# A change to a kernel

A Trainium2 kernel in Tile. Each change is traced through the code before it is run; then its result is given, and at the end why.

## The inputs

From the reference program:

~~~python
D_MODEL = 1024
BATCH = 1
SEQ = 256
DEPTH = 2
N_EVEN = (DEPTH + 1) // 2
N_ODD = DEPTH // 2
GROUP_WIDTH = D_MODEL // 2
RET_HEADS = 4
RET_HEAD_DIM = GROUP_WIDTH // RET_HEADS
RET_W = RET_HEADS * RET_HEAD_DIM
RET_THETA = 10000.0
DIFF_HEADS = 4
DIFF_HEAD_DIM = GROUP_WIDTH // (2 * DIFF_HEADS)
DIFF_V_DIM = 2 * DIFF_HEAD_DIM
DIFF_QK_W = 2 * DIFF_HEADS * DIFF_HEAD_DIM
DIFF_V_W = DIFF_HEADS * DIFF_V_DIM
ROPE_THETA = 500000.0
DIFF_ROT_DIM = DIFF_HEAD_DIM // 4
MLA_HEADS = 4
MLA_Q_RANK = 256
MLA_KV_RANK = 128
MLA_NOPE = 64
MLA_ROPE = 32
MLA_V = GROUP_WIDTH // MLA_HEADS
GLA_HEADS = 4
GLA_K_DIM = GROUP_WIDTH // 2 // GLA_HEADS
GLA_V_DIM = GROUP_WIDTH // GLA_HEADS
GLA_K_W = GLA_HEADS * GLA_K_DIM
GLA_V_W = GLA_HEADS * GLA_V_DIM
GLA_GATE_RANK = 16
GLA_TAU = 16.0
CHUNK = 64
Q_BLOCK = 128
N_GROUPS = 4
EXPERTS_PER_GROUP = 8
N_EXPERTS = N_GROUPS * EXPERTS_PER_GROUP
TOP_K_IN_GROUP = 2
D_EXPERT = 512
MOE_BLOCK = 128
ALPHA = (2.0 * DEPTH) ** 0.25
def setup_inputs(seed=0):
    out = dict(first_inputs(seed))
    for name, value in second_inputs(seed + 1).items():
        if name != "x":
            out[name + "_2"] = value
    return out
def setup_inputs(seed=0):
    import zlib
    import numpy as np
    out = dict(_drawn_inputs(seed))
    spreads = {}
    factors = {'ev_lk1': 6.237,
     'ev_lq2': 6.317,
     'ev_lk2': 2.933,
     'ev_subln': 8.0,
     'od_q_norm': 8.0,
     'od_w_uq': 3.669,
     'od_kv_norm': 8.0,
     'od_gla_w2_f': 4.565,
     'od_gla_w2_b': 4.024,
     'od_gla_norm': 8.0,
     'moe_b_grp': 8.0,
     'moe_b_exp': 8.0,
     'pool_scale_2': 8.0,
     'hgrn_norm_g_2': 8.0}
    for name, (base, spread) in spreads.items():
        noise = np.random.default_rng([zlib.crc32(name.encode()), seed]).standard_normal(out[name].shape)
        drawn = base * np.exp(spread * noise) if base else spread * noise
        out[name] = __import__('jax').numpy.asarray(drawn.astype(out[name].dtype))
    for name, factor in factors.items():
        out[name] = (out[name] * factor).astype(out[name].dtype)
    return out
~~~

## The kernel

This version passes the check below. Parts that the changes do not touch are left out, as marked.

~~~python
import math
from contextlib import ExitStack, contextmanager
import numpy as np
import concourse.bass as bass
import concourse.tile as tile
from concourse import mybir
F32 = mybir.dt.float32
F32R = mybir.dt.float32r
I32 = mybir.dt.int32
U32 = mybir.dt.uint32
AF = mybir.ActivationFunctionType
ALU = mybir.AluOpType
# ... lines 13 to 15 left out
P = 128
T = 256
D = 1024
KC = D // P
# ... lines 20 to 24 left out
EPS_RMS = 1e-6
NO_SYNC = mybir.DependencyInfo(mybir.DependencyClass.NoSync, mybir.DependencyReason.DATA)
QUARTERS = [(0, 0), (0, 1), (1, 0), (1, 1)]
HALVES = [(0, 0), (1, 0), (0, 1), (1, 1)]
class Net:
# ... lines 30 to 35 left out
        self.sb = pool("sb", 2)
        self.wk = pool("wk", 3)
        self.sm = pool("sm", 2)
        self.ps = pool("ps", 4, space=PSUM)
        self.acc = pool("acc", 1, space=PSUM)
# ... lines 41 to 44 left out
        self.seq, self.ahead, self.early, self.ready, self.last = [], [], [], [], {}
        self.turn, self.slots = 0, []
        self.pairs, self.late, self.ep = 0, [], None
    def constants(self):
# ... lines 49 to 61 left out
        self.half = self.cp.tile([P, 1], F32, name="half")
# ... lines 63 to 70 left out
    def phase(self, slots=""):
        with ExitStack() as es:
            pool = lambda name, bufs: es.enter_context(self.tc.tile_pool(name=self.nm(name), bufs=bufs, reuse_waits="tile"))
# ... lines 74 to 81 left out
        self.turn, self.slots = 0, []
    def nm(self, s):
        self.n += 1
        return f"{s}_{self.n}"
    def load(self, src):
        slots = self.slots or [(self.ring, "w")]
# ... lines 88 to 122 left out
    def split(self, src, n=2048, late=False):
        nc = self.nc
        hi = self.wk.tile([P, 2048], F32R, tag="wh", name=self.nm("wh"))
        lo = self.wk.tile([P, 2048], F32R, tag="wl", name=self.nm("wl"))
# ... lines 127 to 140 left out
        for _ in range(n):
# ... lines 142 to 177 left out
    def new_mT(self):
        return [self.wk.tile([P, KC, T], F32R, tag=t, name=self.nm("mT")) for t in ("wh", "wl")]
    def put_T(self, src, blk, k0, xT):
        nc = self.nc
        pt = self.ps.tile([P, 4, P], F32, tag="ps", name=self.nm("pt"))
# ... lines 183 to 197 left out
    def turned(self, out, src, j):
        self.nc.tensor.matmul(out, src, self.ident, is_transpose=True, start=j == 0, stop=False, skip_group_check=True)
    def residual(self, acc, xf, pieces=QUARTERS):
        for blk, h in pieces:
            for j in range(4):
                self.turned(acc[blk][h][:, j * P:j * P + P], xf[blk][h][:, j], j)
    def keep_busy(self, bank, n, any=None):
        bank = bank.rearrange("p a b -> p (a b)") if len(bank.shape) == 3 else bank
        for _ in range(n):
            self.nc.tensor.matmul(bank, self.zero, self.any if any is None else any, start=True, stop=True)
    def new_xf(self):
        return self.sb.tile([P, 4, P], F32, tag="xf", name=self.nm("xf"), bufs=4)
    def norm(self, acc, ln, parts, out=None, plan=None, order=QUARTERS, first=None, idle=0):
        nc, sm = self.nc, self.sm
        V, S, G = nc.vector, nc.scalar, nc.gpsimd
        z = [self.sb.tile([P, 2, 512], F32, tag="n", name=self.nm("n")) for _ in range(2)]
        gain, offset = ln if out is not None else (ln, self.offset[1])
        tile = lambda sh, name: sm.tile([P] + sh, F32, tag=name, name=self.nm(name))
        st, mv = ([tile(sh, n) for _ in range(2)] for sh, n in (([2, 6], "bn"), ([2], "mv")))
        rs = {}
        xf = [[None] * 2 for _ in range(2)]
        pts = {}
        def bn(blk, h):
            V.bn_stats(st[blk][:, h], acc[blk][h])
        def root(blk):
            V.bn_aggr(mv[blk], st[blk])
            rs[blk] = self.root(mv[blk][:, 1:2], EPS_LN / ALPHA ** 2)
        def gained(blk, h):
            V.scalar_tensor_tensor(z[blk][:, h], acc[blk][h], mv[blk][:, 0:1], gain[h], ALU.subtract, ALU.mult)
        def scaled(blk, h):
            S.activation(z[blk][:, h], z[blk][:, h], AF.Copy, scale=rs[blk])
        def last(blk, h):
            V.scalar_tensor_tensor(z[blk][:, h], z[blk][:, h], rs[blk], offset[:, h], ALU.mult, ALU.add)
            (S if h else nc.sync).dma_start(out[blk * P:(blk + 1) * P, h * 512:(h + 1) * 512], z[blk][:, h])
        def busy(blk, h, n):
            pts[blk, h] = self.bank([4, P])
            self.keep_busy(pts[blk, h], n)
        def turn(blk, h):
            if (blk, h) not in pts:
                pts[blk, h] = self.bank([4, P])
            for j in range(4):
                self.turned(pts[blk, h][:, j], z[blk][:, h, j * P:(j + 1) * P], j)
            nc.tensor.matmul(pts[blk, h], offset, self.pick[:, 4 * h:4 * h + 4].unsqueeze(2).to_broadcast([P, 4, P]),
                             start=False, stop=True, skip_group_check=True)
        def whole(blk, h, eng=S):
            xf[blk][h] = self.new_xf()
            return eng.copy(xf[blk][h], pts[blk, h]) if eng is S else V.tensor_copy(xf[blk][h], pts[blk, h])
        def hi(blk, h):
            S.copy(xT[0][:, 4 * h:4 * h + 4, blk * P:(blk + 1) * P], pts[blk, h])
        def lo(blk, h):
            dh, dl = (x[:, 4 * h:4 * h + 4, blk * P:(blk + 1) * P] for x in xT)
            return V.tensor_tensor(dl, pts[blk, h], dh.bitcast(F32), ALU.subtract)
        with self.tc.manual_schedule():
# ... lines 251 to 283 left out
            turn(0, 0)
            scaled(0, 1)
            turn(0, 1)
            if plan:
# ... lines 288 to 290 left out
                plan(xf, turn, whole)
# ... lines 292 to 297 left out
            for h in range(2):
                hi(0, h)
                lo(0, h)
# ... lines 301 to 306 left out
            turn(1, 0)
            turn(1, 1)
            for h in range(2):
                first(xT, 0, h, pairs[2], True)
            for h in range(2):
                hi(1, h)
                b = lo(1, h)
# ... lines 314 to 321 left out
    def ffn(self, pre, ln_i, out=None):
        with self.phase():
# ... lines 324 to 326 left out
            def first(x, blk, h, i, end):
                w0 = [t.rearrange("p (g k f) -> p g k f", g=2, k=KC) for t in self.ready[0]]
                for k in range(4 * h, 4 * h + 4):
                    nc.tensor.matmul(o0[blk], x[i // 2][:, k, blk * P:(blk + 1) * P], w0[i % 2][:, :, k], start=i == k == 0, stop=end and k == KC - 1)
            xf, (xh, _) = pre(first=first)
# ... lines 332 to 336 left out
            def do_down(c, hh, hl, pieces):
# ... lines 338 to 340 left out
                for blk, h in pieces:
                    s = slice((c % 2) * D + h * 512, (c % 2) * D + h * 512 + 512)
                    bs = slice(blk * P, (blk + 1) * P)
                    self.mm3(acc[blk][h], (hh[:, bs], hl[:, bs]), (dh[:, s], dl[:, s]), False, c == NFC - 1, skip_group_check=True)
# ... lines 345 to 347 left out
            def summed(h, bank):
                nc.vector.tensor_reduce(h, bank.rearrange("p i t -> p t i"), AX.X, ALU.add)
            def parted(h):
                hh = self.pb.tile([P, T], F32R, tag="hh", name=self.nm("hh"), bufs=KEPT)
                hl = self.pb.tile([P, T], F32R, tag="hl", name=self.nm("hl"), bufs=KEPT)
                two = nc.scalar.copy(hh, h), nc.vector.tensor_tensor(hl, h, hh.bitcast(F32), ALU.subtract)
# ... lines 354 to 364 left out
            for c in range(1, NFC):
                wh, wl = self.take()
# ... lines 367 to 369 left out
                for g, t in enumerate((sl, h)):
                    ps = self.ps.tile([P, 2, T], F32, tag="ps", name=self.nm("gu"))
                    for k in range(KC):
                        s = slice((g * KC + k) * P, (g * KC + k + 1) * P)
                        nc.tensor.matmul(ps, wh[:, s], x2[:, k], start=k == 0, stop=False, skip_group_check=True)
                        nc.tensor.matmul(ps[:, 0], wl[:, s], xh[:, k], start=False, stop=k == KC - 1, skip_group_check=True)
# ... lines 376 to 378 left out
                    if c == 1 and g == 0:
                        pt = self.bank([T])
                        for blk in range(2):
                            nc.tensor.transpose(pt[:, blk * P:(blk + 1) * P], h0[:, blk * P:(blk + 1) * P], self.ident)
                        done.append((0, *parted(pt)))
                nc.vector.scalar_tensor_tensor(h, sl, 0.5 / ALPHA, h, ALU.mult, ALU.mult)
                done.append((c, *parted(h)))
# ... lines 386 to 402 left out
    def router_weights(self, wr, br):
        nc = self.nc
        w = self.ep.tile([P, KC * 40], F32, tag="wr", name=self.nm("wr"), bufs=1)
        nc.sync.dma_start(w, wr)
        bb = self.ep.tile([P, 40], F32, tag="br", name=self.nm("br"), bufs=1)
        nc.sync.dma_start(bb, br.to_broadcast([P, 40]))
        return w, bb
    def router(self, w):
# ... lines 411 to 413 left out
        L, M, R, G = tile([40], "L"), tile([32], "M", F32R), tile([32], "R"), tile([32], "G")
        cnt = sm.tile([1, 32], F32, tag="r_cnt", name=self.nm("cnt"))
        b = {}
        def logits(xf, blk, h):
            if blk == h == 0:
                bank = self.acc.tile([P, 512], F32, tag="a00", name=self.nm("pl"))
                b["pl"] = bank[:, 0:80].rearrange("p (b e) -> p b e", b=2)
                b["pr"] = bank[:, 80:176].rearrange("p (b e) -> p b e", b=3)
            for k in range(4 * h, 4 * h + 4):
                nc.tensor.matmul(b["pl"][:, blk], xf[blk][h][:, k % 4], w[:, 40 * k:40 * k + 40], start=k == 0, stop=k == KC - 1)
# ... lines 424 to 430 left out
        def choose():
            nc.vector.tensor_tensor(L, b["pl"], bb.unsqueeze(1).to_broadcast([P, 2, 40]), ALU.add)
            b["gm"], gi = top(L[:, :, 0:8], "g")
            V = tile([32], "V")
            nc.vector.tensor_tensor(V, self.igrp.unsqueeze(1).to_broadcast([P, 2, 32]), gi[:, :, 0:1].to_broadcast([P, 2, 32]), ALU.not_equal)
            nc.vector.scalar_tensor_tensor(V, V, -3.0e38, L[:, :, 8:40], ALU.mult, ALU.add)
            b["em"], ei = top(V, "e")
# ... lines 438 to 455 left out
        def odds():
            gm, em = b["gm"], b["em"]
            d, ge = b["d"], b["ge"] = tile([1], "d"), tile([4], "ge")
            nc.vector.tensor_tensor(ge, L[:, :, 0:4], gm[:, :, 0:1].to_broadcast([P, 2, 4]), ALU.subtract)
            nc.vector.tensor_tensor(d, em[:, :, 1:2], em[:, :, 0:1], ALU.subtract)
# ... lines 461 to 484 left out
    def turn_x(self, xf, blk, h):
        pt = self.bank([512])
        for j in range(4):
            self.nc.tensor.transpose(pt[:, j * P:(j + 1) * P], xf[blk][h][:, j], self.ident)
        return pt.rearrange("p (q k) -> p k q", k=KC)
    def gather_mm(self, pg, S, xr, q, start, stop):
        per = pg.shape[1]
        for j in range(per):
            for i, v in enumerate(xr):
                for b in range(2):
                    self.nc.tensor.matmul(pg[:, j], v[:, b, q * per + j], S[:, b], start=start and j + i + b == 0,
                                          stop=stop and i == len(xr) - 1 and b == 1, skip_group_check=True)
    def gather_out(self, pg, xg, q):
        per = pg.shape[1]
        dst = xg[:, q * per:(q + 1) * per]
        if q % 2:
# ... lines 501 to 510 stand in the diff
        pt = self.ps.tile([P, 2 * P + n], F32, tag="ps", name=self.nm("pst"))
        for b in range(2):
            nc.tensor.transpose(pt[:, b * P:(b + 1) * P], S[:, b], self.ident)
        for b in range(2):
            nc.tensor.matmul(pt[:, 2 * P:2 * P + n], S[:, b], gcol[:, b], start=b == 0, stop=b == 1)
        maps = []
        for i in range(n):
            ST = self.pb.tile([P, 2, P], F32R, tag="ST", name=self.nm("ST"), bufs=3)
            gs = self.pb.tile([P, 1], F32, tag="gs", name=self.nm("gs"), bufs=3)
# ... lines 520 to 525 left out
            maps.append((ST, gs))
        return maps
    def expert_in(self, pu, i, xg, ws):
        for half, w in enumerate(ws):
            for k in range(4):
                for j in range(2):
                    self.nc.tensor.matmul(pu[64 * j:64 * j + 64, i], xg[:, 4 * half + k], w[k][:, 256 * j:256 * j + 256],
                                          start=half + k == 0, stop=half == 1 and k == 3)
    def expert_act(self, pu):
        nc = self.nc
        sl = self.pb.tile([P, 256], F32, tag="sl", name=self.nm("sl"), bufs=1)
        nc.scalar.activation(sl, pu[:, 0], AF.Silu)
        h = self.pb.tile([P, 256], F32, tag="h", name=self.nm("h"))
        return h, nc.vector.tensor_tensor(h, sl, pu[:, 1], ALU.mult)
    def expert_turn(self, h):
        nc = self.nc
        ph = self.ps.tile([P, 2, P], F32, tag="ps", name=self.nm("ph"))
        for c in range(2):
            nc.tensor.transpose(ph[:, c], h.rearrange("p (f c) -> p c f", c=2)[:, c], self.ident)
        hT = self.pb.tile([P, 2, P], F32, tag="hT", name=self.nm("hT"), bufs=1)
        nc.scalar.copy(hT, ph)
        return hT
    def expert_down(self, hT, wd, gs, plain=False):
        nc = self.nc
        py = self.ps.tile([P, 512], F32, tag="ps", name=self.nm("py"))
# ... lines 551 to 555 left out
        if plain:
            yh, yl = (self.pb.tile([P, 512], F32R, tag=f"y{i}", name=self.nm("y"), bufs=1) for i in range(2))
            nc.scalar.activation(yh, py, AF.Copy, scale=gs)
            nc.vector.scalar_tensor_tensor(yl, py, gs, yh.bitcast(F32), ALU.mult, ALU.subtract)
            return yh, yl
        ys = []
        for jj in range(2):
            r, o = (slice(64 * i, 64 * i + 64) for i in (jj, 1 - jj))
            y = self.pb.tile([P, 512], F32R, tag=f"y{jj}", name=self.nm("y"), bufs=1)
            nc.scalar.activation(y[r], py[r], AF.Copy, scale=gs[r])
            nc.vector.scalar_tensor_tensor(y[o], py[r], gs[r], y[r].bitcast(F32), ALU.mult, ALU.subtract)
            ys.append(y)
        return ys
    def combine(self, acc, ST, ys, which=QUARTERS):
        for b, j in which:
            self.nc.tensor.matmul(acc[b][j], ST[:, b], ys[j], start=False, stop=False, skip_group_check=True)
    def combine_last(self, acc, ST, y, b):
        for i, v in enumerate(y):
            for j in range(2):
                r = slice(64 * j, 64 * j + 64)
                self.nc.tensor.matmul(acc[b][j], ST[r, b], v[r], start=False, stop=i == 1, skip_group_check=True)
# ... lines 577 to 591 left out
    def parted_tiles(self, tag):
        if tag == "h":
            return [self.wk.tile([P, 2048], F32R, tag="wh", name=self.nm("w")).bitcast(F32)]
        if tag == "n":
            return [self.sb.tile([P, 2, 512], F32, tag="n", name=self.nm("w")).rearrange("p a b -> p (a b)") for _ in range(2)]
        return [self.new_xf().rearrange("p a b -> p (a b)") for _ in range(4)]
    def load_early(self, tiles, router, *w):
        if not self.early:
            self.routes = self.router_weights(*router)
        for c in tiles:
            t = [self.shared_tile()] if c == "e" else self.x_halves()
            for t in t:
                self.early.append(self.load_tiles(self.expert_stream(*w)[3][1 + len(self.early)], [t]))
    def share_tile(self, n):
        self.lasting = ExitStack()
        self.ep = self.lasting.enter_context(self.tc.tile_pool(name=self.nm("ep"), bufs=n, reuse_waits="tile"))
# ... lines 608 to 613 left out
    def moe(self, slots, pre, *a):
        with self.phase(slots):
            f = self._moe(pre, *a)
        self.free_tile()
        return f
    def _moe(self, pre, wg, wu, wd, ln_i):
        nc, tc = self.nc, self.tc
        E = wg.shape[0]
        vg, vu, vd, stream = self.expert_stream(wg, wu, wd)
        loaded, self.early = self.early, []
        self.turn = len(loaded)
        first = stream[0]
# ... lines 626 to 633 stand in the diff
                else:
# ... lines 635 to 641 stand in the diff
                nc.vector.tensor_tensor(S[:, b], self.iota1.unsqueeze(1).to_broadcast([P, 4, 64]),
                                        R[:, b, e0:e0 + 4].unsqueeze(2).to_broadcast([P, 4, 64]), ALU.is_equal)
            return S
        def xg_tile():
            t = self.wk.tile([P, 2048], F32R, tag="wh", name=self.nm("xg"))
# ... lines 647 to 666 stand in the diff
                turn(1, h)
            whole(1, 0)
            whole(1, 1, V)
            pt[0, 0] = self.turn_x(xf, 0, 0)
            logits(xf, 1, 0)
            logits(xf, 1, 1)
            raw(0, 0)
# ... lines 674 to 686 stand in the diff
            self.residual(acc, xf, QUARTERS[3:])
            count()
            xg = b0["xg"] = xg_tile()
            for g in range(2):
# ... lines 691 to 703 stand in the diff
            with tc.If(total > 0):
                ov = [self.sb.tile([P, 2, 512], F32, tag="n", name=self.nm("ov")) for _ in range(2)]
                for t in ov:
                    nc.vector.memset(t, 0.0)
                ow = self.wk.tile([P, 2048], F32R, tag="wh", name=self.nm("ow")).bitcast(F32)
                with tc.For_i(0, E, 1) as e:
                    n_e = nc.values_load(nbi[0:1, bass.ds(e, 1)], min_val=0, max_val=3)
                    with tc.For_i(0, n_e, 1) as b:
                        rb = self.pb.tile([P, 2], F32, tag="orb", name=self.nm("orb"))
                        bv = self.pb.tile([P, 1], F32, tag="obv", name=self.nm("obv"))
                        gc = self.pb.tile([P, 2, 1], F32, tag="ogc", name=self.nm("ogc"))
                        nc.vector.tensor_copy(rb, R[:, :, bass.ds(e, 1)])
                        nc.vector.tensor_copy(gc, G[:, :, bass.ds(e, 1)])
                        nc.vector.tensor_copy(bv, self.iota1[:, bass.ds(b, 1)])
                        nc.vector.tensor_scalar(bv, bv, 64.0, None, ALU.mult)
                        nc.vector.tensor_scalar(rb, rb, bv, None, ALU.subtract)
                        oS = self.pb.tile([P, 2, 2, 64], F32R, tag="S", name=self.nm("S"))
                        for i in range(2):
                            nc.vector.tensor_scalar(oS[:, i], self.iota1.unsqueeze(1).to_broadcast([P, 2, 64]), rb[:, i:i + 1], None, ALU.is_equal)
                        ox = self.pb.tile([P, KC, 64], F32, tag="y0", name=self.nm("oxg"), bufs=1)
                        self.gather(oS[:, :, 0], 64, xr, ox, 0)
                        (ST, gs), = self.slot_map(flat(oS).bitcast(F32), gc)
                        def again(v, k):
                            for i in range(2):
                                src = v[bass.ds(e, 1), :, 4 * i:4 * i + 4] if k == 4 else v[bass.ds(e, 1), i]
                                nc.scalar.dma_start(ow.rearrange("p (k f) -> p k f", k=k), src.rearrange("o p k f -> (o p) k f"))
                                yield self.quarters(ow)
                        pu = self.bank([2, 256])
                        for i, v in enumerate((vg, vu)):
                            self.expert_in(pu, i, ox, again(v, 4))
                        hT = self.expert_turn(self.expert_act(pu)[0])
                        y = self.expert_down(hT, again(vd, 2), gs)
                        for i in range(2):
                            for j in range(2):
                                po = self.bank([512])
                                nc.tensor.matmul(po, ST[:, i], y[j], start=True, stop=True)
                                nc.vector.tensor_tensor(ov[i][:, j], ov[i][:, j], po, ALU.add)
                for i in range(2):
                    for j in range(2):
                        nc.tensor.matmul(acc[i][j], self.ident, ov[i][:, j], start=False, stop=False, skip_group_check=True)
# ... lines 744 to 746 left out
        fetch(3)
        acc, R, S, xg, G, nbi = (b0[k] for k in ("acc", "R", "S", "xg", "G", "nbi"))
        nxt, pend = None, None
        for e in range(E):
            fetch(6 - len(loaded))
            ws = [loaded.pop(0) for _ in range(6)]
            if e == E - 1:
                self.slots = []
                self.prepare(True)
                ln = self.load_gain(ln_i)
            i = e % 4
            if i == 0 and nxt:
                S, xg = nxt
            x_e = xg[:, :, 64 * i:64 * i + 64]
            with tc.manual_schedule(engines={PE}):
                pu = self.bank([2, 256])
# ... lines 763 to 769 stand in the diff
                if i == 0:
                    nxt = (one_hot(e + 4, R), xg_tile()) if e + 4 < E else None
                if i % 2 == 0:
                    maps = self.slot_map(flat(S[:, :, i:i + 2]).bitcast(F32), G[:, :, e:e + 2], last)
# ... lines 774 to 787 stand in the diff
                hT = self.expert_turn(h)
                for f in then:
                    f()
                pend = ST, self.expert_down(hT, ws[4:6], gs, e == E - 1)
                if e == 0:
                    for f in end:
                        f()
        return lambda **k: self.norm(acc, ln, [lambda b=b: self.combine_last(acc, *pend, b) for b in range(2)], idle=12, **k)
# ... lines 796 to 798 left out
    def granule_tok(self, x, k0, outs, first, last, blks=(0, 1), w=None, **k):
        n = outs[0].shape[-1]
        wh, wl = w or self.take()
        for blk in blks:
            bs = slice(blk * P, (blk + 1) * P)
            for j in range(4):
                s = slice(j * n, (j + 1) * n)
                self.mm3(outs[blk], (x[0][:, k0 + j, bs], x[1][:, k0 + j, bs]), (wh[:, s], wl[:, s]),
                         first and j == 0, last and j == 3, **k)
    def granule_feat(self, x, k0, outs, first, last):
        wh, wl = self.take()
        for c in range(4):
            for j in range(4):
                s = slice(j * 512 + c * P, j * 512 + c * P + P)
                self.mm3(outs[c // 2][:, c % 2], (wh[:, s], wl[:, s]), (x[0][:, k0 + j], x[1][:, k0 + j]),
                         first and j == 0 and c % 2 == 0, last and j == 3, skip_group_check=True)
    def first_slab(self, pre, n=512, whole=False):
        self.pairs = 1
        o = [t[:, :n] for t in self.pair()]
        def first(x, blk, h, i, end, ks=range(4)):
            for k in () if h else ks:
                w = self.ready[k // 4][i % 2]
                j = k % 4 * n
                self.nc.tensor.matmul(o[blk], x[i // 2][:, k, blk * P:(blk + 1) * P], w[:, j:j + n], start=i == k == 0, stop=end and k == KC - 1)
        xf, x = pre(first=first)
        for _ in range(1 + whole):
# ... lines 825 to 838 left out
    def out_proj(self, mT, ks, acc, ends=None, late=True, both=False):
        skip = dict(skip_group_check=True)
# ... lines 841 to 854 left out
    def bank(self, shape):
        return self.ps.tile([P] + shape, F32, tag="ps", name=self.nm("ps"))
# ... lines 857 to 868 left out
    def mean_square_scale(self, z, heads, width, eps, center):
# ... lines 870 to 872 left out
        for blk in range(2):
            for h in range(heads):
                st = sm.tile([P, 6], F32, tag="mss", name=self.nm("mss"), bufs=4)
# ... lines 876 to 883 left out
    def softmax_parts(self, s, scale):
# ... lines 885 to 887 left out
        e = self.pb.tile([P, 2, T], F32, tag="sme", name=self.nm("sme"), bufs=4)
# ... lines 889 to 895 left out
    def transpose_p(self, p):
        nc = self.nc
        pt = self.bank([2, T])
# ... lines 899 to 904 left out
    def rope_tok(self, z, cs, heads, half, eng=None):
        eng = eng or self.nc.gpsimd
        t = self.pb.tile([P, 4, heads, half], F32, tag="rope", name=self.nm("rope"), bufs=1)
        for b in range(2):
            x1, x2 = z[:, b, :, 0:half], z[:, b, :, half:2 * half]
            c = cs[:, 0, b].unsqueeze(1).to_broadcast([P, heads, half])
            s = cs[:, 1, b].unsqueeze(1).to_broadcast([P, heads, half])
            t = self.pb.tile([P, 4, heads, half], F32, tag="rope", name=self.nm("rope"), bufs=1)
            for i, (u, v) in enumerate(((x1, c), (x2, s), (x2, c), (x1, s))):
                eng.tensor_tensor(t[:, i], u, v, ALU.mult)
            eng.tensor_tensor(x1, t[:, 0], t[:, 1], ALU.subtract)
# ... lines 916 to 920 left out
    def _mixer0(self, pre, ln_i, early=lambda t: None):
        nc, A = self.nc, self.A
        pb, p1 = self.pb, self.p1
        xf, x, o = self.first_slab(pre, whole=True)
        new = lambda sh, name: p1.tile([P] + sh, F32, name=self.nm(name))
        e = [self.shared_tile() for _ in range(2)]
# ... lines 927 to 937 left out
        decay = [new([2, T], "decay") for _ in range(4)]
# ... lines 939 to 943 left out
        def decays(last):
# ... lines 945 to 947 left out
            for h in range(4):
                t = pb.tile([P, 2, T], F32, tag="sme", name=self.nm("dtmp"), bufs=4)
# ... lines 950 to 956 left out
        def lam():
# ... lines 958 to 960 left out
            nc.gpsimd.tensor_tensor(nlam, ls[:, 1:2], ls[:, 0:1], ALU.subtract)
# ... lines 962 to 969 left out
        def turn(z, zT):
            for h2 in range(2):
                pt = self.bank([2, T])
# ... lines 973 to 979 left out
        def scores(h):
            e, r = [], []
            for i in range(2):
                rows = slice(64 * i, 64 * i + 64)
                s = self.bank([2, T])
# ... lines 985 to 987 left out
                e.append(ei)
                r.append(ri)
# ... lines 990 to 996 left out
        def values(p, v, o, h):
            if not o:
                o[0] = pb.tile([P, 2, 512], F32, tag="dqk", name=self.nm("o"))
            po = self.bank([2, P])
# ... lines 1001 to 1004 left out
        def diff_norm():
            o = od[0]
            _, rs = self.mean_square_scale([o[:, 0], o[:, 1]], 4, P, EPS_RMS, False)
# ... lines 1008 to 1012 left out
        def rotary(i, o2):
            cb = rot[:, 0].unsqueeze(1).to_broadcast([P, 2, T])
            sb = rot[:, 1].unsqueeze(1).to_broadcast([P, 2, T])
            for c2 in range(2):
                z = qk[:, i, 2 * c2:2 * c2 + 2]
                zs = o2[c2]
                zz = pb.tile([P, 2, T], F32, tag="sme", name=self.nm("zz"), bufs=4)
                nc.vector.tensor_tensor(zz[0:64], zs[64:128], sb[64:128], ALU.mult)
                nc.vector.tensor_tensor(zz[64:128], zs[0:64], sb[0:64], ALU.mult)
                nc.vector.tensor_tensor(z, zs, cb, ALU.mult)
                nc.gpsimd.tensor_tensor(z, z, zz, ALU.add)
        def ret_scores(h):
            st = self.bank([2, T])
            for sb in range(2):
                nc.tensor.matmul(st[:, sb], kT[:, h, sb * P:(sb + 1) * P], qT[:, h], start=True, stop=True)
            rT[h] = pb.tile([P, 2, T], F32, tag="sme", name=self.nm("rpT"), bufs=4)
            nc.vector.scalar_tensor_tensor(rT[h], st, float(RET_SCALE), decay[h], ALU.mult, ALU.mult)
        def ret_norm():
            o = ro[0]
            mean, rs = self.mean_square_scale([o[:, 0], o[:, 1]], 4, P, EPS_LN, True)
            for b in range(2):
                for h in range(4):
                    sl = o[:, b, h * P:(h + 1) * P]
                    nc.vector.tensor_scalar(sl, sl, mean[:, 4 * b + h:4 * b + h + 1], rs[:, 4 * b + h:4 * b + h + 1], ALU.subtract, ALU.mult)
# ... lines 1037 to 1040 left out
        zk = dqk(self.slab(x, [lam, lambda: turn(zq, dT[0])]))
        o = self.slab(x, [lambda: turn(zk, dT[1])])
# ... lines 1043 to 1061 left out
        acc = self.accs()
# ... lines 1063 to 1068 left out
    def decay_consts(self, dirs):
        t = []
        for d in range(dirs):
            t.append(self.p1.tile([P, 512], F32, name=self.nm("cum")))
# ... lines 1073 to 1076 left out
    def decay_sums(self, g, cum, rev):
        out = []
        for b in range(2):
            ps = self.bank([3, P])
            o = 128 * (1 - b)
            self.nc.tensor.matmul(ps, g[b], cum[:, o:o + 384], start=True, stop=True)
            out.append((ps[:, 0:1], ps[:, 1:3]) if b == 0 else (ps[:, 1:2], ps[:, 0:3:2]))
        return out
    def decay_factors(self, g, cum, qT, kT, rev, scale, most, lim):
        nc, pb = self.nc, self.pb
        sums = self.decay_sums(g, cum, rev)
        mid = pb.tile([P, T], F32, tag="mid", name=self.nm("mid"))
        e = pb.tile([P, 4, T], F32, tag="dfe", name=self.nm("dfe"), bufs=1)
# ... lines 1090 to 1102 left out
        lo, hi = (qT, kT) if rev else (kT, qT)
# ... lines 1104 to 1135 left out
        pt = self.ps.tile([1, P], F32, tag="ps", name=self.nm("dop"))
# ... lines 1137 to 1142 left out
    def decay_exact(self, n, g, cum, qT, kT, rev, scale, heads):
        nc, tc, pb = self.nc, self.tc, self.pb
# ... lines 1145 to 1148 left out
        SF = []
        for _ in heads:
            SF.append(pb.tile([P, 2, T], F32, tag="sme", name=self.nm("sf"), bufs=4))
# ... lines 1152 to 1183 left out
        for (_, PT), sf in zip(heads, SF):
# ... lines 1185 to 1189 left out
    def _mixer1(self, pre, ln_i, early=lambda t: None):
        nc, A = self.nc, self.A
        pb, p1 = self.pb, self.p1
# ... lines 1193 to 1234 left out
        def latents():
            _, rq = self.mean_square_scale([c[:, b, 0:256] for b in range(2)], 1, 256, EPS_RMS, False)
            _, rk = self.mean_square_scale([c[:, b, 256:384] for b in range(2)], 1, 128, EPS_RMS, False)
# ... lines 1238 to 1259 left out
        def turn(i, z):
# ... lines 1261 to 1325 left out
        acc = self.accs()
# ... lines 1327 to 1386 left out
    def _mixer2(self, pre, layer, ln_i):
        nc, A = self.nc, self.A
        pb, p1 = self.pb, self.p1
# ... lines 1390 to 1424 left out
        def gates(o2):
            for c2 in range(2):
                hs = slice(2 * c2, 2 * c2 + 2)
                z, out = o2[c2], lf[:, hs]
                t = pb.tile([P, 2, T], F32, tag="sme", name=self.nm("lsf"), bufs=4)
# ... lines 1430 to 1432 left out
                nc.vector.scalar_tensor_tensor(out, z, 0.0, t, ALU.min, ALU.subtract)
# ... lines 1434 to 1446 left out
        def turn_gates(b):
            pt = self.bank([512])
# ... lines 1449 to 1462 left out
        def means(gi):
            pp = self.bank([T])
            gs = slice(gi * P, (gi + 1) * P)
            nc.tensor.matmul(pp[:, 0:144], u[:, 0, gs], band[:, gi, 0:144], start=True, stop=False, skip_group_check=True)
            nc.tensor.matmul(pp[:, 128:256], u[:, 1, gs], band[:, gi, 144:272], start=False, stop=True, skip_group_check=True)
            pls[gi] = pb.tile([P, T], F32, tag="pl", name=self.nm("pl"))
            self.evac(pls[gi], pp, gi)
        def mapped(gi):
            py = self.bank([T])
            nc.tensor.matmul(py, pw[:, gi], pls[gi], start=True, stop=True)
            nc.scalar.activation(mT[0][:, gi], py, AF.Copy, scale=psc[:, gi:gi + 1])
            nc.vector.scalar_tensor_tensor(mT[1][:, gi], py, psc[:, gi:gi + 1], mT[0][:, gi].bitcast(F32), ALU.mult, ALU.subtract)
# ... lines 1475 to 1495 left out
        acc = self.accs()
        self.residual(acc, xf, QUARTERS[2:] + QUARTERS[:2] if self.pairs == 0 else QUARTERS)
        mT = [self.p2.tile([P, KC, T], F32R, name=self.nm("mT")) for _ in range(2)]
        means(0), means(1), decay(3), mapped(0), means(2), mapped(1), means(3), mapped(2), mapped(3)
        skip = dict(skip_group_check=True)
# ... lines 1501 to 1515 left out
    def start(self, src):
        def pre(first):
            nc = self.nc
            xT = self.new_xT()
            x = [self.sb.tile([P, 2, 512], F32, tag="n", name=self.nm("x")) for _ in range(2)]
            xf = [[None] * 2 for _ in range(2)]
            pts = {}
            halves = [slice(0, 1024), slice(1024, 2048)]
            with self.tc.manual_schedule():
                def load_x(blk, h, eng=nc.sync):
                    eng.dma_start(x[blk][:, h], src[blk * P:(blk + 1) * P, h * 512:(h + 1) * 512])
                def turn(blk, h):
                    pt = pts[blk, h] = self.bank([4, P])
                    for j in range(4):
                        nc.tensor.transpose(pt[:, j], x[blk][:, h, j * P:(j + 1) * P], self.ident)
                def x_parts(h):
                    dst = [[t[:, 4 * h:4 * h + 4, blk * P:(blk + 1) * P] for t in xT] for blk in range(2)]
                    for blk in range(2):
                        nc.scalar.copy(dst[blk][0], pts[blk, h])
                    for blk in range(2):
                        nc.vector.tensor_tensor(dst[blk][1], pts[blk, h], dst[blk][0].bitcast(F32), ALU.subtract)
# ... lines 1537 to 1539 left out
                def w_parts(i, c):
                    hi, lo = self.ready[i]
                    nc.scalar.copy(hi[:, c], w[i][:, c])
                    nc.vector.tensor_tensor(lo[:, c], w[i][:, c], hi[:, c].bitcast(F32), ALU.subtract)
                def whole(blk, h):
                    xf[blk][h] = self.new_xf()
                    nc.scalar.copy(xf[blk][h], pts[blk, h])
                g = [self.seq.pop(0) for _ in range(2)]
                w = [self.ring.tile([P, 2048], F32, tag="w", name=self.nm("w")) for _ in range(2)]
# ... lines 1549 to 1556 left out
                for _ in range(2):
                    self.ready.append([self.wk.tile([P, 2048], F32R, tag=t, name=self.nm(t)) for t in ("wh", "wl")])
# ... lines 1559 to 1562 left out
                turn(0, 0)
                turn(1, 0)
# ... lines 1565 to 1569 left out
                turn(0, 1)
                turn(1, 1)
# ... lines 1572 to 1611 left out
def pack_ffn(inp, l, k):
    c = np.ascontiguousarray
    g, u, d = (np.asarray(inp[f"ffn{k}_{n}_2"])[l] for n in ("gate", "up", "down"))
    gu = np.stack([w.reshape(KC, P, NFC, P).transpose(2, 1, 0, 3) for w in (g, u)], 2)
# ... lines 1616 to 1619 left out
    same, up = r // 64 == i // 64, i >= 64
# ... lines 1621 to 1630 left out
def pool_bands():
    r, t = np.arange(T)[:, None], np.arange(T)[None, :]
    out = []
    for w in (2, 4, 8, 16):
        m = ((r <= t) & (r > t - w)) / np.minimum(t + 1, w).astype(np.float32) - (r == t)
        out.append(np.concatenate([m[0:P, 0:144], m[P:T, P:T]], 1))
# ... lines 1637 to 1691 left out
def pack_router(wg, bg, we, be):
    w = np.concatenate([wg, np.zeros((D, 4), np.float32), we], 1)
    b = np.concatenate([bg, np.full(4, -3.0e38, np.float32), be])
    return np.ascontiguousarray(w.reshape(KC, P, 40).transpose(1, 0, 2).reshape(P, KC * 40)), b[None]
# ... lines 1696 to 1719 left out
def network(tc, A, out):
    with ExitStack() as es:
        n = Net(tc, es, A)
        es.enter_context(tc.manual_schedule(engines={SP}))
        mixers = [seq_mixer0(A["ev_in"], A["ev_out"]), seq_mixer1(A["od_in0"], A["od_in"], A["od_out"])]
        for l in range(2):
            n.seq += mixers[l] + [None]
        for l in range(2):
            n.seq += seq_ffn(A[f"s_gu{l}1"], A[f"s_dn{l}1"]) + seq_mixer2(A[f"s_in{l}"], A[f"s_out{l}"]) + seq_ffn(A[f"s_gu{l}2"], A[f"s_dn{l}2"])
        x = n.start(A["x"])
        for l in range(2):
# ... lines 1731 to 1737 stand in the diff
            x = n.ffn(x, 6 + 3 * l, out if l else None)
def kernel(**inputs):
    import concourse.bacc as bacc
    from concourse.bass_utils import run_bass_kernel_spmd
    nc = bacc.Bacc("TRN2", target_bir_lowering=False, num_devices=1, dynamic_dma_scratch_size=256)
    arrays, A = {}, {}
    for name, v in pack(inputs).items():
# ... lines 1745 to 1751 left out
~~~

## The check

Each version is built for the chip and then run in the instruction-level simulator with its race detector on. The run must end, and the outputs must be finite and agree with the reference within bounds. A version can fail by a data race, a semaphore race, a deadlock, NaN or inf, wrong values, a read of memory that it has not written, or a refusal by the build. The simulator fills memory that was never written with NaN and refuses most reads of bytes that still belong to an earlier tile. Tile gives a tile its slot at its first write; tiles of one tag take their slots in the order in which the code first writes them, while other ready work may be reordered; a deadlock over slots is found when the kernel is built.

## Change 1, to the kernel above

~~~diff
--- before.py
+++ after.py
@@ -501,10 +501,10 @@
             self.nc.vector.tensor_copy(dst, pg)
         else:
             self.nc.scalar.copy(dst, pg)
-    def gather(self, S, n, xr, xg, q, s=0):
-        pg = self.bank([512 // n, n])
+    def gather(self, S, n, xr, xg, q):
+        pg = self.bank([2 if n > 64 else 8, n])
         self.gather_mm(pg, S, xr, q, True, True)
-        self.gather_out(pg[:, :, s:], xg[:, :, s:], q)
+        self.gather_out(pg, xg, q)
     def slot_map(self, S, gcol, h=None):
         nc = self.nc
         n = gcol.shape[-1]
@@ -626,8 +626,8 @@
         del stream[:1 + self.turn]
         def fetch(n):
             for _ in range(min(n, len(stream))):
-                if len(stream) <= 6 * (E - 9):
-                    self.turn += next(i for i in range(len(self.slots)) if self.slots[(self.turn + i) % len(self.slots)][0])
+                if len(stream) <= 6 * (E - 8) and self.turn % len(self.slots) >= len(self.slots) - 5:
+                    self.turn += -self.turn % len(self.slots)
                 pool, tag = self.slots[self.turn % len(self.slots)]
                 if pool:
                     loaded.append(self.quarters(self.load(stream.pop(0))))
@@ -635,7 +635,6 @@
                     self.turn += 1
                     loaded.append(self.load_tiles(stream.pop(0), self.parted_tiles(tag)))
         w = self.routes
-        fetch(len(self.slots) - 3 - self.turn)
         def one_hot(e0, R):
             S = self.pb.tile([P, 2, 4, 64], F32R, tag="S", name=self.nm("S"))
             for b in range(2):
@@ -647,20 +646,15 @@
             return t.bitcast(F32).rearrange("p (k s) -> p k s", k=KC)
         flat = lambda S: S.rearrange("p b e s -> p b (e s)")
         logits, choose, rank, ranked, count, odds, gates, more = self.router(w)
-        xr = [self.wk.tile([P, 2, KC, P], F32R, tag="wl", name=self.nm("xr")) for _ in range(2)]
+        x_tile = lambda: self.wk.tile([P, 2, KC, P], F32R, tag="wl", name=self.nm("xr"))
+        x0, xr = x_tile().bitcast(F32), []
+        fetch(len(self.slots) - 3 - self.turn)
         AC, V = nc.scalar, nc.vector
         b0 = {}
         def plan(xf, turn, whole):
-            half = lambda t, h: t[:, :, 64 * h:64 * h + 64]
             def raw(blk, h):
-                if h == 0:
-                    x0.append(self.sb.tile([P, 2, 512], F32, tag="n", name=self.nm("x0")).rearrange("p a b -> p (a b)").rearrange("p (k f) -> p k f", k=KC))
-                AC.copy(half(x0[blk], h), pt[blk, h])
-            def hi(blk):
-                AC.copy(xr[0][:, blk], x0[blk])
-            def lo(blk):
-                V.tensor_tensor(xr[1][:, blk], x0[blk], xr[0][:, blk].bitcast(F32), ALU.subtract)
-            pt, x0 = {}, []
+                AC.copy(x0[:, blk, :, 64 * h:64 * h + 64], pt[blk, h])
+            pt = {}
             for h in range(2):
                 whole(0, h)
                 logits(xf, 0, h)
@@ -674,13 +668,11 @@
             for q in QUARTERS[1:]:
                 pt[q] = self.turn_x(xf, *q)
                 raw(*q)
-            hi(0)
             choose()
             acc = b0["acc"] = self.accs()
             self.residual(acc, xf, QUARTERS[1:3])
             R = b0["R"] = rank()
             odds()
-            hi(1)
             ranked()
             S0 = self.pb.tile([P, 2, 64], F32, tag="sl", name=self.nm("S0"), bufs=1)
             V.tensor_tensor(S0, self.iota1.unsqueeze(1).to_broadcast([P, 2, 64]), R[:, :, 0:1].to_broadcast([P, 2, 64]), ALU.is_equal)
@@ -691,13 +683,11 @@
                 pg = self.bank([4, 64])
                 for k in range(4):
                     for b in range(2):
-                        nc.tensor.matmul(pg[:, k], x0[b][:, 4 * g + k], S0[:, b], start=k + b == 0, stop=b == 1, skip_group_check=True)
+                        nc.tensor.matmul(pg[:, k], x0[:, b, 4 * g + k], S0[:, b], start=k + b == 0, stop=b == 1, skip_group_check=True)
                 (V.tensor_copy if g else AC.copy)(xg[:, 4 * g:4 * g + 4, 0:64], pg)
             self.residual(acc, xf, QUARTERS[:1])
             b0["S"] = one_hot(0, R)
             b0["G"] = gates()
-            for blk in range(2):
-                lo(blk)
             b0["nbi"] = more()
         def overflow():
             total = nc.values_load(nbi[0:1, 32:33], min_val=0, max_val=96)
@@ -763,7 +753,11 @@
                 self.expert_in(pu, 0, x_e, ws[0:2])
                 self.expert_in(pu, 1, x_e, ws[2:4])
                 h, last = self.expert_act(pu)
-                if e == E - 3:
+                if e == 8:
+                    xr += [x_tile() for _ in range(2)]
+                    AC.copy(xr[0], x0)
+                    V.tensor_tensor(xr[1], x0, xr[0].bitcast(F32), ALU.subtract)
+                if e == 17:
                     self.combine(acc, *pend)
                     pend = None
                     overflow()
@@ -774,14 +768,15 @@
                 ST, gs = maps[i % 2]
                 ahead, then = [], []
                 if nxt:
-                    ahead.append(lambda: self.gather(flat(nxt[0]), 256, xr, nxt[1], i))
+                    ahead.append(lambda: self.gather(flat(nxt[0]), 256, xr, nxt[1], i) if e > 8 else
+                                 self.gather(flat(nxt[0]).bitcast(F32), 256, [x0], nxt[1], i))
                 if pend:
                     add = [lambda q=q: self.combine(acc, *pend, [q]) for q in QUARTERS]
                     n = 1 if nxt else 2
                     ahead += add[:n]
                     then += add[n:]
                 if e == 0:
-                    three = [lambda q=q: self.gather(flat(S), 256, xr, xg, q, 64) for q in range(4)]
+                    three = [lambda q=q: self.gather(flat(S)[:, :, 64:].bitcast(F32), 192, [x0], xg[:, :, 64:], q) for q in range(4)]
                     ahead, then, end = three[:1], three[1:2], three[2:] + ahead
                 for f in ahead:
                     f()
@@ -1731,7 +1726,7 @@
             w = [A[f"moe_{k}"][l] for k in ("gate", "up", "down")]
             r = A[f"moe_r{l}"], A[f"moe_b{l}"]
             x = (n.mixer1 if l else n.mixer0)(x, 2 * l, lambda t: n.load_early(t, r, *w))
-            x = n.moe("eexxmmmmmmmrrrrrrwhfn" if l else "eeeeeooxxorrrrrrowhfn", x, *w, 2 * l + 1)
+            x = n.moe("eexxmmmmmmmrrrrrrwwhnf" if l else "eeeeeooxxorrrrrrowwhnf", x, *w, 2 * l + 1)
         for l in range(2):
             x = n.ffn(x, 4 + 3 * l)
             x = n.mixer2(x, l, 5 + 3 * l)
~~~

### Trace

**Step 1. The hunks in order.**
- `gather` loses `s`. Its bank becomes `[2 if n > 64 else 8, n]`, and the output goes to `xg` as passed.
- `fetch` gets a new skip: at 6*(E-8)=144 pieces or fewer, turns in the last five slots jump to the next cycle.
- The first `fetch` moves below `x_tile`. `x0` becomes one `wk` tile of tag `wl`, bitcast to F32, and `xr` starts empty.
- `raw` writes `x0[:, blk, :, ...]`. The old `hi`, `lo` and the two `sb` tiles of tag `n` go.
- The S0 matmuls read `x0[:, b, 4 * g + k]`.
- At `e == 8` two `wl` tiles are made and filled from `x0`.
- `overflow()` moves from `e == E - 3` (29) to `e == 17`.
- Gathers up to e=8 read `[x0]` in F32. The e=0 gather is 192 wide.
- The slot strings end in `wwhnf` and have 22 entries each.

**Step 2. Gather shapes.** For n=256 the bank is [2,256], 2048 bytes. For n=192 it is [2,192], 1536 bytes. For n=64 it is [8,64], 2048 bytes. Each fits one PSUM bank. With n=192 `per` is 2, so q=0..3 covers k=0..7. `dst` is `xg[:, :, 64:][:, 2q:2q+2]`, shape [P,2,192], equal to pg. The rhs `flat(S)[:, :, 64:][:, b]` is [P,192]. Columns 0..63 of xg come from S0 and are not overwritten. The shapes agree.

**Step 3. Accumulation flags.** With `[x0]`, j=0,b=0 starts; j=0,b=1 adds and stops. j=1,b=0 has start False on columns whose bits the first matmul cleared, so it overwrites, and b=1 adds. The Trainium skill's PSUM page states exactly this rule: `first_mm` clears the whole bank's bits on the written quadrants. The sums are right, and no second group is open in that bank.

**Step 4. The bytes of x0.** `pt[blk, h]` is the "p k q" view, [P,8,64], and the destination is [P,8,64]. The calls raw(0,0) and `QUARTERS[1:]` cover all four quarters before the S0 matmuls. ACT writes it through the F32 view, so nothing is rounded. S0 is F32, and S is bitcast to F32 beside it, so both matmul operands are F32. ACT and VectorE may read PSUM and write SBUF. No unwritten part of `x0` is read.

**Step 5. Is xr filled before use?** At e=8, `xr[0]` is the copy and `xr[1]` is `x0` minus it. That block stands before the gather of the same trip, which still takes `[x0]` because `e > 8` is false. At e=9 the gather takes `xr`. The lambdas run in their own trip, e=0's `end` included, so `e` and `i` are current. `overflow` closes over the same list, which `+=` extends. This closes on `if e == 8` preceding `e == 17`.

**Step 6. Tags wl, n and f.** The mapping of the letters is in lines left out; `w` is not traceable from print. `h` and `n` go through `parted_tiles` to `wh` and `n`. Per cycle the positions are w 17,18, h 19, n 20, f 21. In the second cycle they are turns 39..43. Taking stream[0] apart, these are pieces 40..44 of experts 6 and 7. At piece 44 148 remain, above 144, so they are loaded. At turn 61 about 130 remain and the skip fires: 61 % 22 = 17, and turn becomes 66. No loaded weight uses h, n or f after expert 7. If `w` is `wl`, the two `xr` tiles at e=8 find slots that experts before 8 have released, with `x0` in the third.

**Step 7. Does overflow at e=17 find `n` and `wh`?** `ov` needs both slots of `n`; the last weights there belong to expert 7, so both are free. `ow` needs a `wh` slot. At e=17 live `wh` tiles are `xg` for 16..19 and `nxt[1]` for 20..23. `wk` has 3, leaving one for `ow`. Both are satisfied, and at e=29 there had been no `nxt` at all. That difference deserves the same count for every other tag the block uses.

**Step 8. Tags of `pb` in the overflow block.**
- `sl` (bufs=1): the e=17 activation product is already computed, so it is free.
- `h`: expert 17's `h` is live, read by `expert_turn(h)` later, plus one more in the block. It needs two, as at e=29.
- `hT`, `y0`, `y1` (bufs=1): `self.combine(acc, *pend)` has been issued before the block, so the previous readers are ahead of it.
- `ST` and `gs` (bufs=3): maps from e=16 hold at most two, and the block makes one.
- `S`: `oS = self.pb.tile([P, 2, 2, 64], F32R, tag="S", ...)` must be counted next.

**Step 9. Tag S by hand.** At e=16, `S, xg = nxt` makes S the one-hot for 16..19, and `nxt = (one_hot(20, R), xg_tile())` writes another S tile. At e=17 `nxt[0]` still has gathers to serve for i=1,2,3, and its slot_maps at e=20 and 22. The current S is still read at e=18 by `self.slot_map(flat(S[:, :, i:i + 2])...)`. So two S tiles are live, and `oS` is a third. At e=29 `nxt` was None since e=28, and only one was live, so two slots sufficed there.

**Step 10. How many slots has S?** Neither `one_hot` nor `oS` gives `bufs`, so the default of `pb` decides, and its line is left out. The printed code bears on it. `ST` and `gs` state `bufs=3`, and `ST` needs three (pend and two maps), which a default of 3 would make idle. Tiles wanting one state `bufs=1`, and those wanting four state `bufs=4`. `pl` states none, and its order means(0), means(1), mapped(0), means(2) keeps exactly two alive. All of that fits a default of 2. It remains an inference.

**Step 11. Following two slots.** `oS` is first written by VectorE inside the If at e=17. It waits for the S tile of 16..19 to be released. Its last readers are transposes and column matmuls at e=18, on PE. The bank that `slot_map` writes is of tag `ps`, like the block's own banks, so they come after the overflow block's own PE work: the gather reading `oS`. That gather needs `oS` written. The cycle is oS write, release of S, slot_map at 18, overflow gather, oS write. The If is also scheduled as one unit, so the e=18 work cannot slip in. The cycle does not depend on the total being above 0, as slots are assigned when the kernel is built.

**Step 12. Remaining places.** `acc` receives the overflow matmuls with start=False, whichever expert they follow, so sums are unaffected by the move. `pend = None` at e=17 makes `if pend` skip, so nothing is combined twice. The overflow weights go to `ow` through ACT DMAs, with Tile ordering the reuse.

**Step 13. Weighing.** The arithmetic, shapes, first writes and the `wh`, `wl`, `n` counts come out sound. The moved `overflow()` meets two live S tiles instead of one and needs a third slot of tag `S`. With the default of two that the explicit counts point to, the build is expected to find a slot deadlock before anything runs. The doubt is the unseen `pb` count; with three slots, the version would be expected to pass.

Verdict before the run: it deadlocks (chance of passing: 30 in 100).

### Result

The version deadlocked.

~~~text
DeadlockException: Deadlock detected!
Tile S_611_3289 (needed by I-3237, BassTileConditionalBlock from kernel.py::694) is waiting for a slot of tag 'S' of pool 'pb_230' (bufs=2); all of that tag's slots are held by S_513_2732, S_584_3113.
If the tiles on a line above must be live at the same time, raise bufs= for their tag or give some of them another tag.
  line 1743, in kernel: with tile.TileContext(nc) as tc:
~~~

## Trying a fix

Steps 9 to 11 found it, with step 10's count now confirmed by bufs=2: `S_611_3289` is `oS`, and `S_513_2732` and `S_584_3113` are `S` and `nxt[0]`. The `y1` slot is free there, so `oS` can use it until `expert_down` needs it.

~~~diff
--- before.py
+++ after.py
@@ -708,5 +708,5 @@
                         nc.vector.tensor_scalar(bv, bv, 64.0, None, ALU.mult)
                         nc.vector.tensor_scalar(rb, rb, bv, None, ALU.subtract)
-                        oS = self.pb.tile([P, 2, 2, 64], F32R, tag="S", name=self.nm("S"))
+                        oS = self.pb.tile([P, 2, 2, 64], F32R, tag="y1", name=self.nm("S"), bufs=1)
                         for i in range(2):
                             nc.vector.tensor_scalar(oS[:, i], self.iota1.unsqueeze(1).to_broadcast([P, 2, 64]), rb[:, i:i + 1], None, ALU.is_equal)
~~~

Expert 16's `y1` is read by `combine` before the block, and `oS` has its last reads in `slot_map`, before `expert_down` writes the next `y1`. The tile takes 1024 bytes of a 2048-byte slot, so no space is added. The `wh`, `n`, `h` and `ST` counts hold. What remains is a fault that the deadlock hid, likely among the moved weight loads or the early `xr` tiles; that risk is moderate. Chance of passing: 83 in 100.

The patched version passed the check.

The run confirms that `oS` fits the `y1` slot and that no second fault stops this version in the check; the patched version was not run on a chip. The patch cures the fault for the check and keeps `overflow()` at `e == 17`. It gives up a little freedom: `oS` must wait for expert 16's `combine`, and the block's `y1` for `slot_map`. The result does not show whether the run entered the `tc.If` body.

## Why change 1 failed

The deciding rule is that tiles of one tag share `bufs` slots, and that when all of that tag's slots are held, a tile's first write waits until an earlier holder's last use. It comes from how Tile allots slots, and the count of two comes from the message. In the kernel before the change, the block ran at `e == E - 3`, where `nxt` had been None since e=28. One one-hot and `oS` then filled the two slots exactly.

On a chip. The build stops while the instructions are being ordered, so no program exists and nothing reaches a chip.

The trace in hindsight. The forecast was right. Step 9 decided it by counting two live one-hots at e=17 against one at e=29, and step 11 followed the wait around to the e=18 `slot_map`. Step 10 rested on a left-out line, and the message settled its inference. Step 6 left the slot letter `w` open; the patched version passes with the same slot strings, so that doubt does not fail the check. Steps 2 to 5 and the `ov` and `ow` counts of step 7 concern code that the patched version keeps, and it passes.

To carry over. When a block that allocates tiles is moved to another loop trip, recount for every tag it uses which tiles are live at the new trip, prefetched next-group tiles included, against that tag's `bufs`. Follow the last readers of each holder to see whether they are ordered after the block.
